# A change to a kernel

A Trainium2 kernel in Tile. Each change is traced through the code before it is run; then its result is given, and at the end why.

## The inputs

From the reference program:

~~~python
D_MODEL = 1024
BATCH = 1
SEQ = 256
DEPTH = 2
HEAD_DIM = 64
A_HEADS = 4
A_KEY_DIM = 64
A_VAL_DIM = 64
A_CHUNK = 16
B_CHANNELS = 256
B_KERNEL = 31
C_HEADS = 4
C_PATTERNS = ((128, 1), (512, 4), (2048, 16))
C_BLOCK = 64
D_HEADS = 4
D_KV_HEADS = 2
D_HALF_WINDOW = 128
ROPE_THETA = 500000.0
ROPE_DIM = HEAD_DIM // 4
FFN_DIM = 2816
N_EXPERTS = 8
TOP_K = 2
EXPERT_DIM = 3584
MOE_BLOCK = 128
A_WIDTH = A_HEADS * A_VAL_DIM
B_WIDTH = B_CHANNELS
C_WIDTH = C_HEADS * HEAD_DIM
D_WIDTH = D_HEADS * HEAD_DIM
MIX_WIDTH = A_WIDTH + B_WIDTH + C_WIDTH + D_WIDTH
IN_SIZES = (A_HEADS * A_KEY_DIM, A_HEADS * A_KEY_DIM, A_HEADS * A_KEY_DIM, A_WIDTH, A_WIDTH,
            B_CHANNELS, B_CHANNELS,
            C_WIDTH, C_WIDTH, C_WIDTH,
            D_WIDTH, D_KV_HEADS * HEAD_DIM, D_KV_HEADS * HEAD_DIM)
IN_WIDTH = sum(IN_SIZES)
DEEPNORM_ALPHA = (2 * DEPTH) ** 0.25
DEEPNORM_BETA = (8 * DEPTH) ** -0.25
LN_EPS = 1e-5
RMS_EPS = 1e-6
NEG_INF = -1e30
def setup_inputs(seed: int = 0) -> dict:
    key = jax.random.key(seed)
    ks = jax.random.split(key, 24)
    nrm = lambda k, shape, scale: jax.random.normal(k, shape, jnp.float32) * scale
    n_dense = (DEPTH + 1) // 2
    n_moe = DEPTH // 2
    return {
        "x": nrm(ks[0], (BATCH, SEQ, D_MODEL), 1.0),
        "c": nrm(ks[1], (BATCH, D_MODEL), 1.0),
        "positions": jnp.broadcast_to(jnp.arange(SEQ, dtype=jnp.int32), (BATCH, SEQ)),
        "w_ada": nrm(ks[2], (DEPTH, D_MODEL, 6 * D_MODEL), 0.1 * D_MODEL ** -0.5),
        "b_ada": nrm(ks[3], (DEPTH, 6 * D_MODEL), 0.01),
        "w_in": nrm(ks[4], (DEPTH, D_MODEL, IN_WIDTH), D_MODEL ** -0.5),
        "w_out": nrm(ks[5], (DEPTH, MIX_WIDTH, D_MODEL), DEEPNORM_BETA * MIX_WIDTH ** -0.5),
        "a_lower_bound": nrm(ks[6], (DEPTH, A_HEADS * A_KEY_DIM), 0.5),
        "a_norm_w": 1.0 + nrm(ks[7], (DEPTH, A_VAL_DIM), 0.02),
        "b_conv_w": nrm(ks[8], (DEPTH, B_KERNEL, B_CHANNELS), B_KERNEL ** -0.5),
        "b_conv_b": nrm(ks[9], (DEPTH, B_CHANNELS), 0.02),
        "b_norm_w": 1.0 + nrm(ks[10], (DEPTH, B_CHANNELS), 0.02),
        "b_norm_b": nrm(ks[11], (DEPTH, B_CHANNELS), 0.02),
        "d_sink": nrm(ks[12], (DEPTH, D_HEADS), 1.0),
        "ln_w": 1.0 + nrm(ks[13], (DEPTH, 2, D_MODEL), 0.02),
        "ln_b": nrm(ks[14], (DEPTH, 2, D_MODEL), 0.02),
        "ffn_w_up": nrm(ks[15], (n_dense, D_MODEL, 2 * FFN_DIM), D_MODEL ** -0.5),
        "ffn_w_down": nrm(ks[16], (n_dense, FFN_DIM, D_MODEL), DEEPNORM_BETA * FFN_DIM ** -0.5),
        "moe_router": nrm(ks[17], (n_moe, D_MODEL, N_EXPERTS), D_MODEL ** -0.5),
        "moe_w_up": nrm(ks[18], (n_moe, N_EXPERTS, D_MODEL, 2 * EXPERT_DIM), D_MODEL ** -0.5),
        "moe_w_down": nrm(ks[19], (n_moe, N_EXPERTS, EXPERT_DIM, D_MODEL), DEEPNORM_BETA * EXPERT_DIM ** -0.5),
    }
def setup_inputs(seed=0):
    import zlib
    import numpy as np
    out = dict(_drawn_inputs(seed))
    spreads = {}
    factors = {'b_ada': 3.317,
     'a_lower_bound': 4.691,
     'a_norm_w': 23.037,
     'b_conv_b': 4.759,
     'b_norm_w': 23.973,
     'b_norm_b': 8.0,
     'd_sink': 70.593}
    for name, (base, spread) in spreads.items():
        noise = np.random.default_rng([zlib.crc32(name.encode()), seed]).standard_normal(out[name].shape)
        drawn = base * np.exp(spread * noise) if base else spread * noise
        out[name] = __import__('jax').numpy.asarray(drawn.astype(out[name].dtype))
    for name, factor in factors.items():
        out[name] = (out[name] * factor).astype(out[name].dtype)
    return out
~~~

## The kernel

This version passes the check below. Parts that the changes do not touch are left out, as marked.

~~~python
import math
from contextlib import ExitStack
import numpy as np
import concourse.bass as bass
from concourse import mybir
F32 = mybir.dt.float32
F32R = mybir.dt.float32r
I32 = mybir.dt.int32
U32 = mybir.dt.uint32
U8 = mybir.dt.uint8
AF = mybir.ActivationFunctionType
ALU = mybir.AluOpType
AX = mybir.AxisListType
P = 128
S = 256
NB = S // P
D = 1024
KD = D // P
DEPTH = 2
NH = 4
HD = 64
# ... lines 22 to 27 left out
NE = 8
EDIM = 3584
FB = 256
NFB = FFN // FB
NEB = EDIM // FB
ALPHA = (2 * DEPTH) ** 0.25
LN_EPS = 1e-5
RMS_EPS = 1e-6
NEG = -1e30
RING = 8
RAW = 4
KS = ((4, 5, 0, 1, 6, 7, 2, 3), (4, 5, 2, 3, 0, 1, 6, 7))
TAIL = 4
AHEAD = 1
HOLD = 3
PAIRS = 6
ORDER = ("0513a24bcaacacacbbcabaabfcfbffff", "01a54a32cabcaabacbcacbabffcfa")
# ... lines 45 to 58 stand in the diff
    mult = (d <= 64).astype(np.int64) + (t[:, None] % 4 == t[None, :] % 4) + (t[:, None] % 16 == t[None, :] % 16)
    with np.errstate(divide="ignore"):
        bias_c = np.where(mult > 0, 8.0 * np.log(np.maximum(mult, 1)), 8.0 * NEG).astype(np.float32)
    bias_d = np.where(d <= 128, 0.0, 8.0 * NEG).astype(np.float32)
    bias = np.stack([bias_c, bias_d]).reshape(2, NB, P, S).transpose(2, 0, 1, 3)
    s, u = np.meshgrid(np.arange(P), np.arange(P), indexing="ij")
    masks = []
    for h in LEVELS:
        same = (s // (2 * h)) == (u // (2 * h))
        masks.append(same & (s // h % 2 != u // h % 2))
    masks.append(s == u)
    masks = np.stack(masks, axis=1).astype(np.float32)
    inv = (np.float64(THETA) ** (-np.arange(HR) * (2.0 / ROPE))).astype(np.float32)
    small = np.zeros((P, SMALL), np.float32)
    small[:, 0:P] = np.eye(P)
    small[:, P:2 * P] = s < u
    small[:, 2 * P:3 * P] = 1.0
    small[:, 3 * P:4 * P] = np.arange(P)
    small[:, 4 * P:4 * P + HR] = inv
# ... lines 78 to 83 stand in the diff
        "k_bias": np.ascontiguousarray(bias),
        "k_masks": np.ascontiguousarray(masks),
        "k_small": small,
    }
def lay_out(i):
    n = {k: np.asarray(v) for k, v in i.items()}
    o = {}
    o["x"] = n["x"].reshape(S, D)
    o["c"] = n["c"].reshape(1, D)
    o["pos"] = n["positions"].reshape(NB, P).T
# ... lines 94 to 100 left out
    order = np.concatenate([z, aq, ai, cq, ck, dq, dk, dv, cv, ag, bv, bg])
# ... lines 102 to 113 left out
    def up(w, nb):
        lead = w.shape[:-2]
        w = w.reshape(*lead, 2, 4, P, 2, nb, FB)
        k = len(lead)
        return w.transpose(*range(k), k + 4, k, k + 2, k + 1, k + 3, k + 5)
# ... lines 119 to 126 left out
def trunk(tc, a, dbg=None):
    nc = tc.nc
    ctx = ExitStack()
    V, A, T, G = nc.vector, nc.scalar, nc.tensor, nc.gpsimd
    const = ctx.enter_context(tc.tile_pool(name="const", bufs=1))
    base = ctx.enter_context(tc.tile_pool(name="base", bufs=1))
    sml = ctx.enter_context(tc.tile_pool(name="sml", bufs=2))
# ... lines 134 to 136 left out
        if dbg is not None and name in dbg:
            nc.gpsimd.dma_start(a[name], ap)
    def bank(tag):
        return psm.tile([P, 512], F32, name=tag, bufs=count[tag])
# ... lines 141 to 143 left out
    work = mix.enter_context(tc.tile_pool(name="mix", bufs=1))
    count = {"pa": 2, "pb": 1, "pc": 1, "wp": 4, "hT": 4, "qS": 2, "FL": 2, "qk": 2, "qT": 2, "att": 2, "attT": 2,
             "aff": 2}
    def s4(name, tag, dt=F32):
        return work.tile([P, 1024], dt, name=name, tag=tag, bufs=count.get(tag, 1))
    def s2(name, tag):
        return work.tile([P, 512], F32, name=name, tag=tag, bufs=count.get(tag, 1))
    def s1(name, dt=F32):
        return base.tile([P, 256], dt, name=name, tag="k1", bufs=8)
    lo_, hi_ = slice(0, HD), slice(HD, P)
    sc = work.tile([P, D], F32, name="sc")
    nc.scalar.dma_start(sc, a["c"].to_broadcast([P, D]))
    small = const.tile([P, SMALL], F32, name="small")
    nc.scalar.dma_start(small, a["k_small"])
# ... lines 158 to 163 stand in the diff
    x = const.tile([P, NB, D], F32, name="x")
    nc.scalar.dma_start(x, a["x"].rearrange("(b p) d -> p b d", p=P))
    lnc = const.tile([P, DEPTH, 2, 2, KD], F32, name="lnc")
    lbr = work.tile([P, DEPTH, NH], F32, name="lbr")
    mraw = s4("mraw", "FL")[:, 0:(len(LEVELS) + 1) * P].rearrange("p (m t) -> p m t", t=P)
    conv = work.tile([P, DEPTH, 2, CONV + 3], F32, name="conv")
    anw = work.tile([P, DEPTH, HD], F32, name="anw")
    pos = work.tile([P, NB], I32, name="pos")
    bias = work.tile([P, 2, NB, S], F32, name="bias")
# ... lines 173 to 183 left out
    def split_w(src, name):
        return halves(load_w(src, name), name)
    def load_w(src, name):
        w = raw(name)
        nc.sync.dma_start(w, src)
        return w
    held = []
    def halves(w, name, at=None):
        out = []
# ... lines 193 to 199 stand in the diff
                split(pair[:, 0], pair[:, 1], wj)
            out.append((pair[:, 0], pair[:, 1]))
        return out
    def mm3(ps, xh, xl, wh, wl, first, last):
        T.matmul(ps, xh, wh, start=first, stop=False)
        T.matmul(ps, xh, wl, start=False, stop=False)
        T.matmul(ps, xl, wh, start=False, stop=last)
    def split(h, lo, src):
        A.copy(h, src)
        return V.tensor_sub(lo, src, h.bitcast(F32))
# ... lines 210 to 212 left out
        V.tensor_scalar(ve, v, eps, None, op0=ALU.add)
        V.tensor_scalar(y.bitcast(U32), ve.bitcast(U32), 1, None, op0=ALU.logical_shift_right)
# ... lines 215 to 223 left out
        for _ in range(3):
# ... lines 225 to 231 left out
    def affine(name, ps, q, cw, cb, n=P, act=False, into=None):
# ... lines 233 to 242 left out
        ps = bank("pa")
# ... lines 244 to 269 left out
        for _ in range(n):
            next(ada, None)
    def gate_rows(l, piece, c):
        last = (l, piece) == (DEPTH - 1, 5)
# ... lines 274 to 317 left out
    def rotary_tables():
        pf = sml.tile([P, NB], F32, name="posf")
# ... lines 320 to 329 left out
        c2 = float((np.array([2 * math.pi - c1], np.float32).view(np.uint32) & np.uint32(0xFFFFF000)).view(np.float32)[0])
# ... lines 331 to 341 left out
    for j, rows in enumerate((lo_, hi_)):
# ... lines 343 to 366 left out
    def mixer(l, hT, meanwhile):
# ... lines 368 to 374 left out
        def tokens(chunk, out):
            ac = acc2()
# ... lines 377 to 383 left out
        def channels(chunk):
            ac = [acc2() for _ in range(2)]
            ps = [ac[c // 2][c % 2][:, 0:S] for c in range(4)]
            for k, (wh, wl) in weights(chunk):
                xh, xl = [t[:, k % 4] for t in hT[k // 4]]
# ... lines 389 to 437 left out
        for what in ORDER[l]:
# ... lines 439 to 448 left out
        for what in "abc":
# ... lines 450 to 452 left out
    def project_out(l, yT):
        accs = [acc2() for _ in range(NB)]
# ... lines 455 to 457 left out
        def step(k, b, w, hs=range(2)):
            wh, wl = w
# ... lines 460 to 463 left out
        ws = {}
# ... lines 465 to 514 left out
        ps = [products(b, U, W) for b in range(NB)]
# ... lines 516 to 539 left out
        for rows, sb, tb in ((lo_, 0, 1), (hi_, 1, 0)):
# ... lines 541 to 567 left out
        ps = bank("pc")[:, 0:S]
# ... lines 569 to 582 left out
        ps = bank("pa").rearrange("p (b n) -> p b n", b=NB)
# ... lines 584 to 594 left out
        ps = bank("pa").rearrange("p (j t) -> p j t", j=2)
# ... lines 596 to 601 left out
    def group_cd(l, qk, vc, put):
# ... lines 603 to 632 left out
        for g in range(2):
            y = s2("ycd", "ycd").rearrange("p (b n) -> p b n", b=NB)
            for b in range(NB):
                ls = sml.tile([P, NH], F32, name="ls")
                pairs = (((0, 2), (1, 3)), ((0, 1), (2, 3)))[g]
                ac = acc2()
                pT = []
                for i, pair in enumerate(pairs):
                    hs = slice(pair[0], pair[1] + 1, pair[1] - pair[0])
                    ps = ac[i].rearrange("p (h t) -> p h t", h=2)
                    for j, h in enumerate(pair):
                        ti, qc, kc, rows, _ = heads[4 * g + h]
# ... lines 645 to 666 left out
                    yield
                po = bank("pb")
                for i, pair in enumerate(pairs):
                    for j, h in enumerate(pair):
                        for sb in range(NB):
                            T.matmul(po[:, h * HD:(h + 1) * HD], pT[i][:, (2 * j + sb) * P:(2 * j + sb + 1) * P],
                                     heads[4 * g + h][4](sb), start=sb == 0, stop=sb == NB - 1)
                V.reciprocal(ls, ls)
                V.tensor_mul(y[:, b].rearrange("p (h d) -> p h d", h=NH), po[:, 0:256].rearrange("p (h d) -> p h d", h=NH),
# ... lines 676 to 700 stand in the diff
            n = slice(512 * h, 512 * h + 512)
            for j in range(2):
                wh, wl = wd[j]
                mm3(ac[h], gh[:, j], gl[:, j], wh[:, n], wl[:, n], first and j == 0, last and j == 1)
    def up_weights(src):
        for q in range(2):
            yield from split_w(src[q], "wup")
    def ffn(hT):
        accs = [acc2() for _ in range(NB)]
        rows = [lambda k, tb=slice(b * P, (b + 1) * P): [t[:, k % 4, tb] for t in hT[k // 4]] for b in range(NB)]
        def downs(f, gs):
            wd = split_w(a["f_dn"][f], "fdn")
            for b in range(NB):
                glu_down(accs[b], gs[b], wd, f == 0, f == NFB - 1)
        prev = None
        for f in range(NFB):
            gs = glu_up(up_weights(a["f_up"][f]), *rows)
            if prev is not None:
                downs(f - 1, prev)
            prev = gs
            feed(FEED[f])
            if f == 5:
# ... lines 723 to 758 stand in the diff
        nc.sync.dma_start(ring[n % RING], a["m_up"][e, f, i] if i < 2 else a["m_dn"][e, f])
    def start_fetching():
        for i in range(RING):
            ring.append(raw("ring") if i < RAW else work.tile([P, 2048], F32, name="rawb", bufs=RING - RAW))
            fetch(i)
    def moe(xn, cw, cb, g2):
        lg = sml.tile([P, NB, NE], F32, name="lg")
        of = const.tile([P, 4 * NB, NE], F32, name="of")
        ind, gate, rank = [of[:, NB * j:NB * j + NB] for j in range(3)]
        V.tensor_copy(of[:, 4 * NB - 1], slots[:, 0:NE])
        tops = []
        for b in range(NB):
# ... lines 771 to 785 left out
            tops.append((top, o2))
        show("d_lg", lg)
        ps = bank("pc")
        T.matmul(ps[:, 0:NE], tri, ind[:, 0], start=True, stop=True)
        T.matmul(ps[:, 8:16], ones, ind[:, 0], start=True, stop=False)
        T.matmul(ps[:, 8:16], tri, ind[:, 1], start=False, stop=True)
        T.matmul(ps[:, 16:24], ones, ind[:, 0], start=True, stop=False)
        T.matmul(ps[:, 16:24], ones, ind[:, 1], start=False, stop=True)
        V.tensor_copy(of[:, 2 * NB:3 * NB + 1], ps[:, 0:24].rearrange("p (b e) -> p b e", e=NE))
# ... lines 795 to 802 stand in the diff
                V.tensor_sub(d[:, 0:1], top[:, 0:1], top[:, 1:2])
                V.tensor_sub(d[:, 1:2], top[:, 1:2], top[:, 0:1])
                A.activation(d, d, AF.Sigmoid)
                for j in range(2):
                    V.tensor_scalar(o2[:, j], o2[:, j], d[:, j:j + 1], None, op0=ALU.mult)
                V.tensor_add(gate[:, b], o2[:, 0], o2[:, 1])
        pairs.extend(work.tile([P, 2, 1024], F32R, name=f"pair{i}") for i in range(PAIRS))
        accs = [acc2() for _ in range(2)]
# ... lines 811 to 822 stand in the diff
            V.scalar_tensor_tensor(key, of[:, 3 * NB], float(NE), prior, op0=ALU.mult, op1=ALU.add)
            big = s1("big").rearrange("p (m e) -> p m e", e=NE)
            V.tensor_tensor(big[:, 0:NE], key[:, None, :].to_broadcast([P, NE, NE]), key[:, :, None].to_broadcast([P, NE, NE]), op=ALU.is_gt)
            place_ = sml.tile([P, NE], F32, name="place")
            V.tensor_reduce(place_, big[:, 0:NE], axis=AX.X, op=ALU.add)
            one = s1("one")[:, 0:NE * NE].rearrange("p (m e) -> p m e", e=NE)
            V.tensor_tensor(one, turns[:, :, None].to_broadcast([P, NE, NE]), place_[:, None, :].to_broadcast([P, NE, NE]), op=ALU.is_equal)
            for h in range(2):
                o = of[:, 4 * h:4 * h + 4]
                big = s1("big").rearrange("p (j m e) -> p j m e", j=4, e=NE)
                V.tensor_mul(big, o[:, :, None, :].to_broadcast([P, 4, NE, NE]), one[:, None].to_broadcast([P, 4, NE, NE]))
                V.tensor_reduce(inT[:, 4 * h:4 * h + 4], big, axis=AX.X, op=ALU.add)
# ... lines 835 to 843 stand in the diff
            return [[t[:, j + b, q:q + 1] for b in range(NB)] for j in ((4 if r else 2) * NB, 0, NB)]
        def rows(q, r, n, xe, xr, tag="pc"):
            rank, ind, _ = of_turn(q, r)
            sel = work.tile([P, NB, P], F32, name="sel")
            for b in range(NB):
                V.tensor_scalar(sel[:, b, 0:n], slots[:, 0:n], rank[b], ind[b], op0=ALU.is_equal, op1=ALU.mult)
            yield
            for h in range(2):
                ps = bank(tag)
                for k in range(4):
                    kk = 4 * h + k
                    for b in range(NB):
                        T.matmul(ps[:, k * n:(k + 1) * n], xn[b][:, kk * P:(kk + 1) * P], sel[:, b, 0:n], start=b == 0, stop=b == NB - 1)
                yield from LAG
                t = affine("xef", ps, h, cw, cb, n, into=None if xr is None else xr[:, 4 * h:4 * h + 4].rearrange("p k t -> p (k t)"))
                if xe is not None:
                    split(*[xe[:, 4 * h:4 * h + 4, :, j] for j in range(2)], t[:, 0:4 * n].rearrange("p (k t) -> p k t", k=4))
# ... lines 861 to 872 stand in the diff
            yield
            ps = bank("pc").rearrange("p (k t) -> p k t", k=4)
            for b in range(NB):
# ... lines 876 to 936 stand in the diff
                while queue and next(queue[0], queue) is queue:
                    queue.pop(0)
# ... lines 939 to 1012 stand in the diff
            ys = [work.tile([P, 512], F32, name="y_e", bufs=2) for _ in range(2)]
            for q in range(2):
                V.tensor_mul(ys[q], ac[q], g2[:, 512 * q:512 * q + 512])
            mv = sml.tile([P, NB, 2], F32, name="bn_mv2")
            for b in range(NB):
                st = sml.tile([P, 2, 6], F32, name="bn_st")
                for q in range(2):
                    n = slice(512 * q, 512 * q + 512)
                    ps = bank("pa")
                    T.matmul(ps, pT[:, b], ys[q], start=True, stop=True)
                    V.tensor_add(x[:, b, n], x[:, b, n], ps)
                    V.bn_stats(st[:, q], x[:, b, n])
                V.bn_aggr(mv[:, b], st)
            r = rsqrt(mv[:, :, 1], LN_EPS, NB)
            for b in range(NB):
                for q in range(2):
                    n = slice(512 * q, 512 * q + 512)
# ... lines 1030 to 1095 stand in the diff
        for _ in back(0, 0, P, pTs[0]):
            pass
# ... lines 1098 to 1125 stand in the diff
        last = {}
        for q in range(2):
            if l == 0:
                feed(4)
                cw, cb = mods[0, 1], mods[0, 0]
            for b in range(NB):
                last[q, b] = to_T(src[b], b, q, hT, cw, cb, act=l > 0)
            if l == q == 0:
                early = load_w(a["w_in"][0, 0, 0], "win")
# ... lines 1135 to 1143 left out
        if l == 1:
            g2 = gate_rows(1, 5, mods[1, 5])
        accs = project_out(l, yT)
        cw, cb = ln_cols(l, 0, mods[l, 4], mods[l, 3])
        ys = accs
        xn = []
        if l == 0:
            hT = halves_T("hTf")
            for b in range(NB):
                t, done = normalise(b, *residual(b, ys[b], g1))
                xn.append(t)
                last = [to_T(t, b, q, hT, cw, cb) for q in range(2)]
            held.extend([done] + [last[0]] * HOLD)
        else:
            st = [residual(b, ys[b], g1) for b in range(NB)]
            mix.close()
            work = ctx.enter_context(tc.tile_pool(name="moe", bufs=1))
            count = {"pa": 2, "pb": 1, "pc": 1, "qk": 1, "qT": 2, "aff": 2}
# ... lines 1162 to 1166 left out
        if l == 0:
            accs = ffn(hT)
            g2 = mods["gate"]
# ... lines 1170 to 1190 left out
~~~

## The check

Each version is built for the chip and then run in the instruction-level simulator with its race detector on. The run must end, and the outputs must be finite and agree with the reference within bounds. A version can fail by a data race, a semaphore race, a deadlock, NaN or inf, wrong values, a read of memory that it has not written, or a refusal by the build. The simulator fills memory that was never written with NaN and refuses most reads of bytes that still belong to an earlier tile. Tile gives a tile its slot at its first write; tiles of one tag take their slots in the order in which the code first writes them, while other ready work may be reordered; a deadlock over slots is found when the kernel is built.

## Change 1, to the kernel above

~~~diff
--- before.py
+++ after.py
@@ -45,14 +45,15 @@
 LAG = (None,)
 PROJ = (1, 0)
 FEED = (2, 2, 2, 3, 3, 3, 3, 3, 3, 3, 0)
+QD = 32
 PACKED = 4 * P + HR
-PLACES = PACKED + HD + P
+FOLD4 = PACKED + HD + P
+PLACES = FOLD4 + QD + P
 SMALL = PLACES + 2 * NE
 LEVELS = (1, 2, 4, 8, 16, 32)
-TURNS = (0, 3, 4, 1, 7, 6, 5, 2)
-HEAVY = TURNS.index(1)
-LIGHT = 3
-SHARES = ((4, 3, 3, 2, 2), (3, 3, 3, 2, 1, 2), (3, 3, 3, 2, 1, 2))
+TURNS = (0, 7, 1, 6, 2, 5, 3, 4)
+SEGMENTS = ((0, 1), (2, 3), (4, 5), (6,), (7,))
+LEAD = (4, 0, 0)
 def shape_constants():
     t = np.arange(S)
     d = np.abs(t[:, None] - t[None, :])
@@ -78,6 +79,8 @@
     place = np.arange(P) % HD
     small[:, PACKED:PACKED + HD] = place[:, None] == np.arange(HD)
     small[:, PACKED + HD:PACKED + HD + P] = place - np.arange(P)
+    small[:, FOLD4:FOLD4 + QD] = (np.arange(P) % QD)[:, None] == np.arange(QD)
+    small[:, FOLD4 + QD:FOLD4 + QD + P] = np.arange(P) % QD
     small[:, PLACES:PLACES + NE] = TURNS
     small[:, PLACES + NE:] = [NE * S * 2] + [-e for e in range(1, NE)]
     return {
@@ -158,6 +161,7 @@
     ident, tri, ones = small[:, 0:P], small[:, P:2 * P], small[:, 2 * P:3 * P]
     slots, inv = small[:, 3 * P:4 * P], small[:, 4 * P:4 * P + HR]
     fold, place = small[:, PACKED:PACKED + HD], small[:, PACKED + HD:PACKED + HD + P]
+    fold4, slots4 = small[:, FOLD4:FOLD4 + QD], small[:, FOLD4 + QD:FOLD4 + QD + P]
     turns, prior = small[:, PLACES:PLACES + NE], small[:, PLACES + NE:PLACES + 2 * NE]
     bac = const.tile([P, DEPTH, 6, KD], F32, name="bac")
     nc.scalar.dma_start(bac, a["b_ada_c"])
@@ -193,7 +197,8 @@
         for j in range(2):
             wj = w[:, 1024 * j:1024 * j + 1024]
             if at is not None:
-                pair = pairs[(2 * at + j) % PAIRS]
+                pair = pairs[taken[0] % PAIRS]
+                taken[0] += 1
             else:
                 pair = work.tile([P, 2, 1024], F32R, name=f"{name}{j}", tag="wp", bufs=count["wp"])
             with tc.issue_after(held.pop(0).ins) if held else ExitStack():
@@ -676,25 +681,33 @@
                              ls[:, :, None].to_broadcast([P, NH, HD]))
             show(f"d_y{'cd'[g]}{l}", y)
             put(4 + 2 * g, y)
-    def glu_up(ws, *rows, into=None):
+    def glu_up(ws, *rows):
         ps = [bank("pa") for _ in rows]
         for i, w in enumerate(ws):
             for k in (2 * i, 2 * i + 1):
                 wh, wl = [t[:, 512 * (k % 2):512 * (k % 2) + 512] for t in w]
                 for p, x_ in zip(ps, rows):
                     mm3(p, *x_(k), wh, wl, k == 0, k == KD - 1)
-        out = []
-        for p in ps:
-            g = s1("g_act")
-            A.activation(g, p[:, 0:FB], AF.Silu)
-            V.tensor_mul(g, g, p[:, FB:2 * FB])
-            ps2 = bank("pb")
-            for j in range(2):
-                T.transpose(ps2[:, j * P:(j + 1) * P], g[:, j * P:(j + 1) * P], ident)
-            gh, gl = into or [s1(n, F32R).rearrange("p (j t) -> p j t", j=2) for n in ("g_h", "g_l")]
-            split(gh, gl, ps2[:, 0:FB].rearrange("p (j t) -> p j t", j=2))
-            out.append((gh, gl))
-        return out
+        return [glu_finish(glu_gate(p)) for p in ps]
+    def glu_gate(p):
+        g = s1("g_act")
+        A.activation(g, p[:, 0:FB], AF.Silu)
+        V.tensor_mul(g, g, p[:, FB:2 * FB])
+        return g
+    def glu_products(ws, x_):
+        p = bank("pa")
+        for i, w in enumerate(ws):
+            for k in (2 * i, 2 * i + 1):
+                wh, wl = [t[:, 512 * (k % 2):512 * (k % 2) + 512] for t in w]
+                mm3(p, *x_(k), wh, wl, k == 0, k == KD - 1)
+        return glu_gate(p)
+    def glu_finish(g):
+        ps2 = bank("pb")
+        for j in range(2):
+            T.transpose(ps2[:, j * P:(j + 1) * P], g[:, j * P:(j + 1) * P], ident)
+        gh, gl = [s1(n, F32R).rearrange("p (j t) -> p j t", j=2) for n in ("g_h", "g_l")]
+        split(gh, gl, ps2[:, 0:FB].rearrange("p (j t) -> p j t", j=2))
+        return gh, gl
     def glu_down(ac, g, wd, first, last):
         gh, gl = g
         for h in range(2):
@@ -723,36 +736,25 @@
                 mods["gate"] = gate_rows(0, 5, mods[0, 5])
         downs(NFB - 1, prev)
         return accs
-    def in_turn(q):
-        return [(q, g, i) for f in range(NEB + 1) for g, i in ((f, 0), (f, 1), (f - 1, 2)) if 0 <= g < NEB]
-    def together():
-        out, f = [], 0
-        for m, share in enumerate(SHARES):
-            g = 0
-            for j, n in enumerate(share):
-                out += [(m, "ups", f + j)] if j < len(share) - 1 else []
-                out += [(m, "first", 0)] if j == 0 else []
-                for _ in range(n):
-                    out.append((m, "light", g))
-                    g += 1
-                    if 0 < j < len(share) - 1 and _ == 0:
-                        out.append((m, "downs", f + j - 1))
-                    if j == len(share) - 2 and _ == n - 1:
-                        out.append((m, "downs", f + j))
-            f += len(share) - 1
-            out += [(m, "flush", 0)] + [(m, "end", g) for g in range(NEB)]
-        return out
-    def parts_together():
-        for m, what, f in together():
-            q = HEAVY if what in ("ups", "downs") else HEAVY + 1 + m
-            if what in ("ups", "light"):
-                yield from ((q, f, 0), (q, f, 1))
-            elif what in ("downs", "end"):
-                yield q, f, 2
-    GROUP = slice(3 * NEB * HEAVY, 3 * NEB * (HEAVY + LIGHT + 1))
-    plan = [p for q in range(NE) for p in in_turn(q)]
-    plan[GROUP] = parts_together()
-    ring, pairs, who = [], [], []
+    def parts_in(order):
+        for k in range(len(order) + 2):
+            if k < len(order):
+                yield from ((*order[k], i) for i in range(2))
+            if k >= 2:
+                yield (*order[k - 2], 2)
+    def blocks_of(q):
+        return [(q, f) for f in range(NEB)]
+    def merged(g):
+        h, lt = SEGMENTS[g]
+        n = NEB - LEAD[g]
+        at = [((f - LEAD[g] + 1) / n, 1, h, f) for f in range(LEAD[g], NEB)] + [((f + 0.9) / NEB, 0, lt, f) for f in range(NEB)]
+        return blocks_of(h)[:LEAD[g]] + [(q, f) for _, _, q, f in sorted(at)]
+    def in_pieces(g):
+        return [p for q in SEGMENTS[g] for p in parts_in(blocks_of(q))]
+    plan = []
+    for g, turns_ in enumerate(SEGMENTS):
+        plan += parts_in(merged(g)) if len(turns_) == 2 else in_pieces(g)
+    ring, pairs, who, taken = [], [], [], [0]
     def fetch(n):
         q, f, i = plan[n]
         e = who[q] if q else 0
@@ -795,8 +797,6 @@
         cnt = const.tile([P, 3, NE], I32, name="cnt")
         flag = const.tile([P, 2, NE], F32, name="flag")
         V.tensor_scalar(flag[:, 0], of[:, 3 * NB], HD + 0.5, None, op0=ALU.is_lt)
-        V.tensor_copy(cnt[:, 0], of[:, 3 * NB])
-        counts = [nc.values_load(cnt[0:1, 0, 0:1], min_val=0, max_val=S)]
         def gates():
             for b, (top, o2) in enumerate(tops):
                 d = sml.tile([P, 2], F32, name="topd")
@@ -811,12 +811,12 @@
         def columns(t, n, at=0):
             return t[:, at:at + KD * n * 2].rearrange("p (k t j) -> p k t j", k=KD, j=2)
         xes = [work.tile([P, KD * P * 2], F32R, name=f"xe{i}") for i in range(2)]
-        xo = []
+        xrs = [work.tile([P, KD, P], F32, name=f"xr{i}") for i in range(2)]
+        xls = [work.tile([P, KD, QD], F32, name=f"xl{i}") for i in range(2)]
+        xov = work.tile([P, KD, QD], F32, name="xov")
         pTs = [work.tile([P, NB, P], F32, name=f"pT{i}") for i in range(2)]
-        po = work.tile([P, NB, P], F32, name="pTo")
-        xrs = [work.tile([P, KD, P], F32, name=f"xr{i}") for i in range(2)]
-        xov = work.tile([P, KD, HD], F32, name="xov")
-        xl = [work.tile([P, KD, HD], F32, name=f"xl{i}") for i in range(2)]
+        pTl = [work.tile([P, NB, P], F32, name=f"pTl{i}") for i in range(2)]
+        pTo = work.tile([P, NB, P], F32, name="pTo")
         inT = const.tile([P, 5 * NB, NE], F32, name="inT")
         def take_turns():
             key = sml.tile([P, NE], F32, name="key")
@@ -835,9 +835,16 @@
             V.tensor_scalar(inT[:, 4 * NB:5 * NB], inT[:, 2 * NB:3 * NB], float(-P), None, op0=ALU.add)
             V.tensor_copy(cnt[:, 1:3], inT[:, 3 * NB:3 * NB + 2])
             V.tensor_scalar(flag[:, 1], inT[:, 3 * NB], HD + 0.5, None, op0=ALU.is_lt)
-            V.tensor_scalar(key[:, 0:1], inT[:, 3 * NB, HEAVY + LIGHT:HEAVY + LIGHT + 1], HD + 0.5, None, op0=ALU.is_gt)
-            V.tensor_scalar(key[:, 1:2], inT[:, 3 * NB, HEAVY:HEAVY + 1], P + HD + 0.5, None, op0=ALU.is_gt)
-            V.tensor_add(cnt[:, 0, 1:2], key[:, 0:1], key[:, 1:2])
+            n = len(LEAD)
+            ns = inT[:, 3 * NB, 0:2 * n].rearrange("p (s j) -> p s j", j=2)
+            kind = sml.tile([P, 4, n], F32, name="kind")
+            V.tensor_scalar(kind[:, 0], ns[:, :, 0], P + 0.5, 1.0, op0=ALU.is_gt, op1=ALU.add)
+            V.tensor_scalar(kind[:, 1], ns[:, :, 0], HD + 0.5, None, op0=ALU.is_gt)
+            V.tensor_scalar(kind[:, 2], ns[:, :, 0], P + QD + 0.5, None, op0=ALU.is_lt)
+            V.tensor_scalar(kind[:, 3], ns[:, :, 1], QD + 0.5, None, op0=ALU.is_lt)
+            V.tensor_mul(kind[:, 0:2], kind[:, 0:2], kind[:, 2:4])
+            V.tensor_mul(kind[:, 0], kind[:, 0], kind[:, 1])
+            V.tensor_copy(cnt[:, 0, 0:n], kind[:, 0])
             who.extend(nc.values_load(cnt[0:1, 2, q:q + 1], engines=[mybir.EngineType.SP], min_val=0, max_val=NE - 1) for q in range(NE))
         def of_turn(q, r):
             t = inT if q or r else of
@@ -861,12 +868,14 @@
         def back(q, r, n, pT):
             rank, _, gate = of_turn(q, r)
             ids = slots
-            if r == 0 or n < P:
+            if n == QD:
+                ids = slots4
+            elif r == 0 or n < P:
                 ids = s1("ids")[:, 0:P]
-            if r == 0:
-                V.scalar_tensor_tensor(ids, place, flag[:, min(q, 1), q:q + 1], slots, op0=ALU.mult, op1=ALU.add)
-            elif n < P:
-                V.tensor_add(ids, place, slots)
+                if r == 0:
+                    V.scalar_tensor_tensor(ids, place, flag[:, min(q, 1), q:q + 1], slots, op0=ALU.mult, op1=ALU.add)
+                else:
+                    V.tensor_add(ids, place, slots)
             wgt = work.tile([P, NB, P], F32, name="wgt")
             for b in range(NB):
                 V.tensor_scalar(wgt[:, b], ids, rank[b], gate[b], op0=ALU.is_equal, op1=ALU.mult)
@@ -876,61 +885,87 @@
                 T.transpose(ps[:, b], wgt[:, b], ident)
             yield from LAG
             V.tensor_copy(pT, ps[:, 0:NB])
-        def scatter(*sums):
+        def scatter(ac, pT, lies=lambda h: slice(0, P)):
             for h in range(2):
                 n = slice(512 * h, 512 * h + 512)
-                ys = []
-                for ac, _ in sums:
-                    y = work.tile([P, 512], F32, name="y_e", bufs=2)
-                    V.tensor_mul(y, ac[h], g2[:, n])
-                    ys.append(y)
+                p = lies(h)
+                y = work.tile([P, 512], F32, name="y_e", bufs=2)
+                V.tensor_mul(y[p], ac[h][p], g2[p, n])
                 yield
                 for b in range(NB):
                     ps = bank("pc")
-                    for i, (y, (_, pT)) in enumerate(zip(ys, sums)):
-                        T.matmul(ps, pT[:, b], y, start=i == 0, stop=i == len(sums) - 1)
+                    T.matmul(ps, pT[p, b], y[p], start=True, stop=True)
                     yield from LAG
                     V.tensor_add(x[:, b, n], x[:, b, n], ps)
-        def pair_sums(ws, xr):
+        def half_of(over):
+            return lambda h: slice(HD * (h ^ over), HD * (h ^ over) + HD)
+        def tiled_sums(n, ws, xr):
             ps = bank("pa")
+            m = P // n
             for k in range(KD):
-                i = k % 2
-                T.matmul(ps[HD * i:HD * i + HD], xr[:, k, 0:HD], ws[k // 4][:, 512 * (k % 4):512 * (k % 4) + 512],
-                         start=k < 2, stop=k >= KD - 2)
+                i = k % m
+                T.matmul(ps[n * i:n * i + n], xr[:, k, 0:n], ws[k // 4][:, 512 * (k % 4):512 * (k % 4) + 512],
+                         start=k < m, stop=k >= KD - m)
             s = s2("pk", "aff")
             A.copy(s, ps)
             return s
-        def pair_gate(s, g):
-            pf = bank("pb")[:, 0:4 * HD].rearrange("p (c t) -> p c t", c=4)
+        def tiled_gate(n, s):
+            pf = bank("pb")[:, 0:4 * n].rearrange("p (c t) -> p c t", c=4)
             for c in range(4):
-                T.matmul(pf[:, c], s[:, c * P:(c + 1) * P], fold, start=True, stop=True)
+                T.matmul(pf[:, c], s[:, c * P:(c + 1) * P], fold if n == HD else fold4, start=True, stop=True)
+            g = s1("pk_g")[:, 0:2 * n].rearrange("p (j t) -> p j t", j=2)
             A.activation(g, pf[:, 0:2], AF.Silu)
             V.tensor_mul(g, g, pf[:, 2:4])
-        def pair_g(s):
-            g = s1("pk_g")[:, 0:2 * HD].rearrange("p (j t) -> p j t", j=2)
-            pair_gate(s, g)
             return g
-        def pair_down(ac, g, wd, first, last):
+        def tiled_down(n, ac, over, g, wd, first, last):
             for h in range(2):
                 for j in range(2):
-                    T.matmul(ac[h][HD * j:HD * j + HD], g[:, j], wd[:, D * j + 512 * h:D * j + 512 * h + 512],
+                    i = j if n == HD else 2 * (h ^ over) + j
+                    T.matmul(ac[h][n * i:n * i + n], g[:, j], wd[:, D * j + 512 * h:D * j + 512 * h + 512],
                              start=first, stop=last)
-        def full_up(ws, xe):
-            return glu_up(ws, lambda k: (xe[:, k, :, 0], xe[:, k, :, 1]))[0]
         def split_part(q, f, i):
             n = plan.index((q, f, i))
-            return ahead[n] if n in ahead else halves(ring[n % RING], "wup" if i < 2 else "mdn", n)
-        def raw_part(q, f, i):
-            return ring[plan.index((q, f, i)) % RING]
+            return ahead[n] if n in ahead else halves(ring[n % RING], "wup" if i < 2 else "mdn", True)
         def over_with(q, f, i):
             n = plan.index((q, f, i))
             if n + RING < len(plan):
                 fetch(n + RING)
-        def parts_of(q, main, over):
-            out = [(main, columns(xes[q % 2], P) if main == P else xrs[q % 2], accs[q % 2])]
-            if over:
-                out.append((over, columns(xo[-1], P) if over == P else xov, accs[1 - q % 2]))
+        def used(q, f, which, parts, do):
+            pairs_ = [w for i in which for w in split_part(q, f, i)] if any(p[0] == P for p in parts) else None
+            tiled = any(p[0] < P for p in parts)
+            if not tiled:
+                for i in which:
+                    over_with(q, f, i)
+            tiles = [ring[plan.index((q, f, i)) % RING] for i in which]
+            out = [do(p, pairs_ if p[0] == P else tiles) for p in parts]
+            if tiled:
+                for i in which:
+                    over_with(q, f, i)
             return out
+        def segment(order, parts, until=None):
+            taken[0] = 2 * AHEAD
+            ups, gs = {}, {}
+            def up(p, ws):
+                return glu_products(ws, lambda k: (p[1][:, k, :, 0], p[1][:, k, :, 1])) if p[0] == P else tiled_sums(p[0], ws, p[1])
+            for k in range(len(order) + 2):
+                if k < len(order):
+                    q, f = order[k]
+                    ups[k] = used(q, f, (0, 1), parts[q], up)
+                if 1 <= k <= len(order):
+                    q, f = order[k - 1]
+                    gs[k - 1] = [glu_finish(u) if p[0] == P else tiled_gate(p[0], u) for p, u in zip(parts[q], ups.pop(k - 1))]
+                if k >= 2:
+                    q, f = order[k - 2]
+                    if (q, f) == until:
+                        drain()
+                    of_part = {id(p): g for p, g in zip(parts[q], gs.pop(k - 2))}
+                    def down(p, ws):
+                        if p[0] == P:
+                            glu_down(p[2], of_part[id(p)], ws, f == 0, f == NEB - 1)
+                        else:
+                            tiled_down(p[0], p[2], p[3], of_part[id(p)], ws[0], f == 0, f == NEB - 1)
+                    used(q, f, (2,), parts[q], down)
+                tick(2)
         queue = []
         def tick(n=1):
             for _ in range(n):
@@ -939,74 +974,59 @@
         def drain():
             while queue:
                 tick()
-        def prepare(q, tag="pc"):
-            yield from rows(q, 0, P, columns(xes[q % 2], P), xrs[q % 2], tag)
-            yield from back(q, 0, P, pTs[q % 2])
-        def prepare_over(q, over):
-            yield from rows(q, 1, over, *((columns(xo[-1], P), None) if over == P else (None, xov)))
-            yield from back(q, 1, over, po)
-        def prepare_group():
-            yield from prepare_over(HEAVY, HD)
-            yield from rows(HEAVY + 1, 0, HD, None, xl[0])
-        def used(q, f, which, parts, do):
-            pairs_ = [w for i in which for w in split_part(q, f, i)] if any(n == P for n, *_ in parts) else None
-            both = any(n < P for n, *_ in parts)
-            if not both:
-                for i in which:
-                    over_with(q, f, i)
-            tiles = [raw_part(q, f, i) for i in which]
-            out = [do(p, pairs_ if p[0] == P else tiles) for p in parts]
-            if both:
-                for i in which:
-                    over_with(q, f, i)
-            return out
-        def up_sums(q, f, parts):
-            return used(q, f, (0, 1), parts, lambda p, ws: full_up(ws, p[1]) if p[0] == P else pair_sums(ws, p[1]))
-        def ups(q, f, parts):
-            return [g if n == P else pair_g(g) for (n, _, _), g in zip(parts, up_sums(q, f, parts))]
-        def downs(q, f, gs, parts, first=None, last=None):
-            first, last = [f == g if v is None else v for v, g in ((first, 0), (last, NEB - 1))]
-            of_part = {id(p): g for p, g in zip(parts, gs)}
-            def do(p, ws):
-                if p[0] == P:
-                    glu_down(p[2], of_part[id(p)], ws, first, last)
+        def prepare(q, i, tag="pc"):
+            yield from rows(q, 0, P, columns(xes[i], P), xrs[i], tag)
+            yield from back(q, 0, P, pTs[i])
+        def prepare_over(q):
+            yield from rows(q, 1, QD, None, xov)
+            yield from back(q, 1, QD, pTo)
+        def prepare_segment(g):
+            if g < len(SEGMENTS):
+                yield from prepare(SEGMENTS[g][0], g % 2)
+                if len(SEGMENTS[g]) == 2:
+                    yield from rows(SEGMENTS[g][1], 0, QD, None, xls[g % 2])
+                    yield from back(SEGMENTS[g][1], 0, QD, pTl[g % 2])
+        def pending(g):
+            return scatter(accs[g % 2], pTs[g % 2])
+        def pair(g, over):
+            h, lt = SEGMENTS[g]
+            i = g % 2
+            if over:
+                queue.append(prepare_over(h))
+                drain()
+            if g:
+                queue.append(pending(g - 1))
+            queue.append(prepare_segment(g + 1))
+            parts = {h: [(P, columns(xes[i], P), accs[i], 0)], lt: [(QD, xls[i], accs[1 - i], 0)]}
+            if over:
+                parts[h].append((QD, xov, accs[1 - i], 1))
+            segment(merged(g), parts)
+            queue.append(scatter(accs[1 - i], pTl[i], half_of(0)))
+            if over:
+                queue.append(scatter(accs[1 - i], pTo, half_of(1)))
+            drain()
+        def alone(q, g, main, over, before, after):
+            i = g % 2
+            parts = [(main, columns(xes[i], P) if main == P else xrs[i], accs[i], 0)]
+            queue.extend(before)
+            if over:
+                drain()
+                if over == P:
+                    xo = columns(work.tile([P, KD * P * 2], F32R, name="xo", tag="xo"), P)
+                    queue.append(rows(q, 1, P, xo, None))
                 else:
-                    pair_down(p[2], of_part[id(p)], ws[0], first, last)
-            used(q, f, (2,), parts, do)
-        def expert(q, main, over):
-            if over == P:
-                xo.append(work.tile([P, KD * P * 2], F32R, name="xo", tag="big", bufs=1))
-            parts = parts_of(q, main, over)
+                    xo = work.tile([P, KD, HD], F32, name="xo64", tag="xo")
+                    queue.append(rows(q, 1, HD, None, xo))
+                queue.append(back(q, 1, over, pTo))
+                drain()
+                parts.append((over, xo, accs[1 - i], 0))
+            queue.extend(after)
+            segment(blocks_of(q), {q: parts})
             if over:
-                queue.append(prepare_over(q, over))
-                drain()
-            prev = None
-            for f in range(NEB):
-                gs = ups(q, f, parts)
-                if f == 0:
-                    if q:
-                        queue.append(scatter((accs[1 - q % 2], pTs[1 - q % 2])))
-                        if over:
-                            drain()
-                    if q + 1 < NE:
-                        queue.append(prepare(q + 1))
-                        if q + 1 == HEAVY and not over:
-                            queue.append(prepare_group())
-                tick()
-                if prev is not None:
-                    downs(q, f - 1, prev, parts)
-                    tick()
-                prev = gs
-            downs(q, NEB - 1, prev, parts)
-            if over:
-                queue.append(scatter((accs[1 - q % 2], po)))
-                if q + 1 == HEAVY:
-                    queue.append(prepare_group())
+                queue.append(scatter(accs[1 - i], pTo))
             drain()
-            if q + 1 == NE:
-                finish()
         def finish():
-            ac, pT = accs[1 - NE % 2], pTs[1 - NE % 2]
+            ac, pT = [t[(len(SEGMENTS) - 1) % 2] for t in (accs, pTs)]
             ln = ring[len(plan) % RING].rearrange("p (r d) -> p r d", r=2)
             for r in range(2):
                 nc.sync.dma_start(ln[:, r], a["ln"][1, 1, r:r + 1, :].to_broadcast([P, D]))
@@ -1030,66 +1050,38 @@
                     V.scalar_tensor_tensor(x[:, b, n], x[:, b, n], mv[:, b, 0:1], ln[:, 0, n], op0=ALU.subtract, op1=ALU.mult)
                     V.scalar_tensor_tensor(x[:, b, n], x[:, b, n], r[:, b:b + 1], ln[:, 1, n], op0=ALU.mult, op1=ALU.add)
                     (nc.sync if q else nc.scalar).dma_start(a["out"][b * P:(b + 1) * P, n], x[:, b, n])
-        def group(main, over):
-            q = HEAVY
-            other = accs[1 - q % 2], pTs[1 - q % 2]
-            parts = parts_of(q, main, over)
-            gl = work.tile([P, 2 * NEB, HD], F32, name="gl", tag="big", bufs=1)
-            ends = [sum(len(s) - 1 for s in SHARES[:m]) for m in range(LIGHT + 1)]
-            gs, later = {}, []
-            def resume():
-                for do in later:
-                    do()
-                later.clear()
-            for m, what, f in together():
-                if what == "ups":
-                    gs[f] = up_sums(q, f, parts)
-                    resume()
-                    def pair_gs(f=f):
-                        gs[f] = [g if n == P else pair_g(g) for (n, _, _), g in zip(parts, gs[f])]
-                    later.append(pair_gs)
-                elif what == "first":
-                    queue.append(scatter(other))
-                    if over:
-                        drain()
-                    queue.append(back(q + 1 + m, 0, HD, other[1]))
-                    if m + 1 < LIGHT:
-                        queue.append(rows(q + 2 + m, 0, HD, None, xl[(m + 1) % 2]))
-                elif what == "light":
-                    s = up_sums(q + 1 + m, f, [(HD, xl[m % 2], None)])[0]
-                    resume()
-                    later.append(lambda s=s, g=gl[:, 2 * f:2 * f + 2]: pair_gate(s, g))
-                elif what == "downs":
-                    if f == ends[m + 1] - 1:
-                        resume()
-                    downs(q, f, gs.pop(f), parts, f == ends[m], f == ends[m + 1] - 1)
-                    if f == ends[m + 1] - 1:
-                        drain()
-                        queue.append(scatter((accs[q % 2], pTs[q % 2]), *([(other[0], po)] if over else [])))
-                        tick(2)
-                elif what == "flush":
-                    resume()
-                    drain()
-                    if m + 1 == LIGHT and q + LIGHT + 1 < NE:
-                        queue.append(prepare(q + LIGHT + 1))
-                else:
-                    downs(q + 1 + m, f, [gl[:, 2 * f:2 * f + 2]], [(HD, None, other[0])])
-                tick()
-            drain()
-        def any_expert(q, n):
+        def any_turn(q, g, n, before, after):
             most = S if not q else min(S, 2 * S // TURNS[q])
-            one_of([(P + HD, P, P), (P, P, HD), (HD, P, 0), (0, HD, 0)], q, n, most)
-        def one_of(kinds, q, n, most):
+            one_of([(P + HD, P, P), (P, P, HD), (HD, P, 0), (0, HD, 0)], q, g, n, most, before, after)
+        def one_of(kinds, q, g, n, most, before, after):
             (over_, *how), rest = kinds[0], kinds[1:]
-            if not rest:
-                expert(q, *how)
-            elif most <= over_:
-                one_of(rest, q, n, most)
+            if not rest or most > over_:
+                if not rest:
+                    alone(q, g, *how, before(), after())
+                    return
+                with tc.If(n > over_) as c:
+                    alone(q, g, *how, before(), after())
+                with c.Else():
+                    one_of(rest, q, g, n, most, before, after)
             else:
-                with tc.If(n > over_) as c:
-                    expert(q, *how)
-                with c.Else():
-                    one_of(rest, q, n, most)
+                one_of(rest, q, g, n, most, before, after)
+        def count(q):
+            return nc.values_load(cnt[0:1, 1, q:q + 1], min_val=0, max_val=S)
+        def apart(g):
+            h, lt = SEGMENTS[g]
+            start = 2 * 3 * NEB * g
+            here = slice(start, start + 2 * 3 * NEB)
+            kept, plan[here] = plan[here], in_pieces(g)
+            for n in range(start, start + RING):
+                if plan[n] != kept[n - start]:
+                    fetch(n)
+            any_turn(h, g, count(h), lambda: [pending(g - 1)] if g else [], lambda: [])
+            for _ in pending(g):
+                pass
+            for _ in prepare(lt, g % 2):
+                pass
+            any_turn(lt, g, count(lt), lambda: [], lambda: [prepare_segment(g + 1)])
+            plan[here] = kept
         for _ in rows(0, 0, P, columns(xes[0], P), xrs[0], "pa"):
             pass
         gates()
@@ -1098,28 +1090,22 @@
         ahead = {}
         ahead.update({n: split_part(*plan[n]) for n in range(AHEAD)})
         take_turns()
-        any_expert(0, counts[0])
-        counts += [nc.values_load(cnt[0:1, 1, q:q + 1], min_val=0, max_val=S) for q in range(1, NE)]
-        apart = nc.values_load(cnt[0:1, 0, 1:2], min_val=0, max_val=2)
-        for q in range(1, HEAVY):
-            any_expert(q, counts[q])
-        with tc.If(apart > 0) as c:
-            kept, plan[GROUP] = plan[GROUP], [p for j in range(LIGHT + 1) for p in in_turn(HEAVY + j)]
-            for n in range(GROUP.start, GROUP.start + RING):
-                fetch(n)
-            for q in range(HEAVY, HEAVY + LIGHT + 1):
-                any_expert(q, counts[q])
-            plan[GROUP] = kept
-        with c.Else():
-            with tc.If(counts[HEAVY] > P) as d:
-                group(P, HD)
-            with d.Else():
-                with tc.If(counts[HEAVY] > HD) as d:
-                    group(P, 0)
-                with d.Else():
-                    group(HD, 0)
-        for q in range(HEAVY + LIGHT + 1, NE):
-            any_expert(q, counts[q])
+        kind = [nc.values_load(cnt[0:1, 0, 0:1], min_val=0, max_val=2)]
+        for g, turns_ in enumerate(SEGMENTS):
+            if len(turns_) == 2:
+                with tc.If(kind[g] > 1) as c:
+                    pair(g, True)
+                with c.Else():
+                    with tc.If(kind[g] > 0) as c2:
+                        pair(g, False)
+                    with c2.Else():
+                        apart(g)
+            else:
+                any_turn(turns_[0], g, counts[turns_[0]], lambda: [pending(g - 1)], lambda: [prepare_segment(g + 1)])
+            if g == 0:
+                kind += [nc.values_load(cnt[0:1, 0, i:i + 1], min_val=0, max_val=2) for i in range(1, len(LEAD))]
+                counts = {t[0]: count(t[0]) for t in SEGMENTS if len(t) == 1}
+        finish()
     src = [x[:, b] for b in range(NB)]
     for l in range(DEPTH):
         hT = halves_T(f"hT{l}")
~~~

### Trace

1. Hunks in order, what each touches.
- Constants: `QD = 32`, `FOLD4`, new `TURNS`, `SEGMENTS`, `LEAD`; `PLACES` moves by 160 columns.
- `small` fill and views: `fold4`, `slots4`.
- `halves`: the `pairs` index becomes the counter `taken[0]`.
- `glu_up` is split into `glu_gate`, `glu_products`, `glu_finish` (banks `pa`, `pb`; tags of `s1`).
- The plan is rebuilt from `parts_in`, `merged`, `in_pieces`.
- The first `counts` load goes; the buffers become `xrs`, `xls`, `xov`, `pTs`, `pTl`, `pTo`.
- `take_turns` writes `kind` into `cnt[:, 0, 0:3]`.
- `back` gets a `QD` case; `scatter` gets `lies`; `tiled_*` replace `pair_*`.
- `segment`, `pair`, `alone`, `apart`, `prepare_segment` replace `expert` and `group`; the driver loop is new.

2. Constants. `small` gains 32 + 128 columns, both filled: `small[:, FOLD4:FOLD4 + QD]` and the next `P` columns. `PLACES` starts where they end, and the views use the same bounds. 640 bytes per partition are added, while the `gl` tile goes away. No unwritten column remains.

3. `halves`. The old index was `2 * at + j`. `AHEAD = 1` takes pairs 0 and 1, and `segment` restarts with `taken[0] = 2 * AHEAD`, so every branch begins at pair 2 whatever another branch traced. Reuse after six is a rewrite of a named tile, whose readers precede it in the code, and Tile orders that.

4. Plan at g = 0. `merged(0)` opens with four blocks of turn 0 because `LEAD[0]` is 4. `parts_in` then gives (0,0,0),(0,0,1),(0,1,0),(0,1,1),(0,2,0),(0,2,1),(0,0,2),(0,3,0). `segment` consumes ups of block k, then downs of block k-2, in that order, so `fetch(n + RING)` always refills the slot just used. In `apart` the first eight parts are the same eight, so nothing is refetched, and `here` spans 84 entries in both plans. The ring matches.

5. PSUM of the 32-row tiles. In `tiled_sums` with n = 32, m = 4, k = 0..3 start and k = 4..7 stop, in rows 32*(k%4). Each quadrant holds one group, and the Trainium skill's PSUM page says `first_mm` clears the bank only on the quadrants written, so one start does not erase another. In `tiled_down`, over = 0 puts h = 0 in quadrants 0,1 and h = 1 in 2,3; over = 1 takes the opposite halves of the same banks. `half_of(0)` reads rows 0:64 for h = 0 and 64:128 for h = 1, and `slots4` gives p % 32, so both j halves are summed by the scatter. The layout agrees.

6. Could the light part overwrite accumulators which `pending(g - 1)` has not read? At g = 1, i = 1, pending reads `accs[0]`, and light writes `accs[1 - i]` = `accs[0]`. `merged(1)` with lead 0 sorts 0.9/14 before 1/14, so light block 0 is order[0] and its down comes at k = 2, after two `tick(2)` calls. Four nexts of `scatter`: multiply h = 0; matmul b = 0; add and matmul b = 1; add, then the multiply of h = 1. Both `ac[h]` reads are emitted by the fourth, just before the down. This closes with no tick to spare.

7. `kind`. Row 0 is 1 + (n0 > 128), times n0 < 160.5, (n0 > 64.5) and (n1 < 32.5). That yields 0, 1 or 2, and cells 0:3 of `cnt[:, 0]` are the only ones loaded. `V.tensor_copy(cnt[:, 0, 0:n], kind[:, 0])` writes them first.

8. Who writes `xls` and `pTl` before each first read? Writers: only `prepare_segment`, through `rows(SEGMENTS[g][1], 0, QD, None, xls[g % 2])` and `back(..., pTl[g % 2])`. Callers: `pair(g)` queues `prepare_segment(g + 1)`, `apart` and the single turns likewise g + 1. At g = 1 the reader takes `xls[1]`, filled during g = 0 by `prepare_segment(1)`. At g = 2 it takes `xls[0]`, filled during g = 1.

9. At g = 0 the reader is `parts = {..., lt: [(QD, xls[i], accs[1 - i], 0)]}` with i = 0, lt = 1. Is there a `prepare_segment(0)`? Before the loop stand `rows(0, 0, P, columns(xes[0], P), xrs[0], "pa")`, `gates()`, `back(0, 0, P, pTs[0])`, `split_part` and `take_turns()`. Of the row and scatter buffers they fill `xes[0]`, `xrs[0]`, `pTs[0]` only. Inside `pair(0, ...)` the queue gets `prepare_over(h)` (writes `xov`, `pTo`) and `prepare_segment(1)` (writes `xes[1]`, `xrs[1]`, `pTs[1]`, `xls[1]`, `pTl[1]`). `until` is never passed, and its branch would only drain.

10. Following the read. The first light block is order[4] or soon after. `used` calls `up`, then `tiled_sums(QD, ws, xls[0])`, whose `xr[:, k, 0:n]` is the stationary operand. `xls[0]` has no earlier writer in the code; its first writer is `prepare_segment(2)` at g = 1. Later `scatter(accs[1 - i], pTl[i], half_of(0))` reads the equally unwritten `pTl[0]`. The four lead blocks leave room for this preparation, but no line performs it.

11. Could the read be skipped at run time? Only if `kind[0]` is 0, when `apart(0)` runs `prepare(lt, 0)` into `xes[0]`, `pTs[0]` and never touches `xls`. That needs the fullest expert at or under 64, over 160, or the least full above 32. With 512 assignments over 8 experts the mean is 64, so the fullest is at least 64; the exact counts cannot be read off. The reading instructions are traced in both `pair` branches in any case, against a tile which has received no slot.

12. Remaining places. `alone` allocates `xo` under one tag and writes it by `rows` before use. `scatter` at rows 64:128 keeps both operands of the matmul on the same partitions, and `y[p]`, `ac[h][p]`, `g2[p, n]` also start together. `finish` picks index (5 - 1) % 2 = 0, the segment 4 accumulators. No second fault appears.

13. Weighing: the only fault found is the light turn of segment 0, whose selected rows and scatter matrix are read before any write. It would show as a read of unwritten memory. The forecast is G, with escape only through the `apart` branch.

Verdict before the run: it reads memory that it has not written, or goes out of bounds (chance of passing: 6 in 100).

### Result

The version read memory that it had not written, or went out of bounds.

~~~text
RuntimeError: Attempt to read data for sbuf tensor xl0_5281 (id: 758) accessed memory that's potentially conflicting with
  - qT1_4177 (line 151, 
~~~

## Trying a fix

Steps 8 to 10 found this fault. The message's `xl0_5281` (id 758) is `xls[0]`; `qT1_4177` and line 151 belong to the earlier tile, and the text is cut there. A repair must write `xls[0]` and the equally unwritten `pTl[0]` ahead of their reads in both branches of `pair(0, ...)`.

~~~diff
--- before.py
+++ after.py
@@ -997,4 +997,6 @@
             if g:
                 queue.append(pending(g - 1))
+            else:
+                queue.extend([rows(lt, 0, QD, None, xls[0]), back(lt, 0, QD, pTl[0])])
             queue.append(prepare_segment(g + 1))
             parts = {h: [(P, columns(xes[i], P), accs[i], 0)], lt: [(QD, xls[i], accs[1 - i], 0)]}
~~~

The queue at g = 0 starts with `rows`, whose last write to `xls[0]` comes at the fourth tick. The first light block is `order[4]`, reached after eight ticks, and `pTl[0]` is filled by the sixth, long before its scatter. No tag is added, though `xls[0]` and `pTl[0]` are now live earlier. The remaining risk is a fault hidden behind the first, such as slots of the tag `k1` or the open groups in separate quadrants; a pass is likelier. Chance of passing: 77 in 100.

The patched version passed the check.

The run confirms that the preparation closes the refused read, and no second fault showed; the branches of `pair` were not tested one by one, and the patched version was not run on a chip. The patch cures the fault and keeps the design of the change: the six ticks of the preparation fall within the first three of the four blocks of `LEAD[0]`. That `rows` writes `xls[0]` rests on the `into` argument of `affine`, whose body is left out. It could also stand before the loop, after `take_turns()`, where it would run for `apart(0)` too, which does not need it.

## Why change 1 failed

The check refuses most reads of bytes that still belong to an earlier tile, this matmul's read of `xls[0]` among them, and this rule decides the case; that no writer precedes the read comes from the code.

Before the change, `prepare_group` filled `xl[0]` with `rows(HEAVY + 1, 0, HD, None, xl[0])` during the turn before the group, and `back(q + 1 + m, 0, HD, other[1])` made the scatter matrix. The change put the first light turn into segment 0, which has no segment before it.

By the code a chip on this branch would multiply stale bytes as expert rows, and would later scatter with an unwritten `pTl[0]`: wrong output (not run).

The trace in hindsight. Steps 8 and 9 decided it; step 10 followed the read. Recounted and holding: order[4], the eight leading parts, 84 plan entries, and four nexts of `scatter` before the first light down at g = 1.

Step 11 is false in three places. "a tile which has received no slot": the message shows the tile placed, on bytes that may conflict with an earlier one. "never touches `xls`": `apart(0)` queues `prepare_segment(1)`, which can write `xls[1]` and `pTl[1]`; only `xls[0]` and `pTl[0]` stay untouched there. And it takes turn 0 for the fullest expert, while `e = who[q] if q else 0` gives turn 0 expert 0, so the bound of 64 on the fullest says nothing of `kind[0]`.

Step 11 could not read the expert counts; the message shows that the read was reached, which settles that doubt if it comes from the run, as is likely.

The patched version keeps the margin "with no tick to spare" of step 6, and it passed. The trace named no second fault, and none showed.

To carry over. When a pipelined loop prepares step g + 1 during step g and a change adds buffers to that preparation, check that the prologue fills the new buffers for g = 0, and that this preparation is emitted before their first read.
